# A change to a kernel

A Trainium2 kernel in raw Bass. Each change is traced through the code before it is run; then its result is given, and at the end why.

## The inputs

From the reference program:

~~~python
D_MODEL = 1024
BATCH = 1
SEQ = 256
DEPTH = 2
HEAD_DIM = 64
NSA_HEADS = 8
NSA_GROUPS = 2
CMP_BLOCK = 32
CMP_STRIDE = 16
CMP_HIDDEN = 256
SEL_BLOCK = 64
SEL_TOPK = 8
NSA_WINDOW = 512
SWA_HEADS = 8
SWA_GROUPS = 2
SWA_WINDOW = 128
FOX_HEADS = 8
FOX_GATE_BIAS = 3.0
Q_BLOCK = 128
REL_BUCKETS = 32
REL_MAX_DIST = 128
D_FF = 2816
N_BRANCH = 3
LN_EPS = 1e-5
DN_ALPHA = (2 * DEPTH) ** 0.25
DN_BETA = (8 * DEPTH) ** -0.25
W_A = NSA_HEADS * HEAD_DIM
KV_A = NSA_GROUPS * HEAD_DIM
W_B = SWA_HEADS * HEAD_DIM
KV_B = SWA_GROUPS * HEAD_DIM
W_C = FOX_HEADS * HEAD_DIM
D_IN = W_A + 6 * KV_A + 3 * NSA_HEADS + W_B + 2 * KV_B + 3 * W_C + FOX_HEADS
N_MIXERS = 2
SSD_D_INNER = 2 * D_MODEL
SSD_HEAD_DIM = 64
SSD_N_HEADS = SSD_D_INNER // SSD_HEAD_DIM
SSD_N_GROUPS = 4
SSD_HEADS_PER_GROUP = SSD_N_HEADS // SSD_N_GROUPS
SSD_D_STATE = 128
SSD_D_CONV = 4
SSD_CHUNK = 128
SSD_CONV_DIM = SSD_D_INNER + 2 * SSD_N_GROUPS * SSD_D_STATE
ATT_HEAD_DIM = 64
ROPE_THETA = 500000.0
def setup_inputs(seed=0):
    out = dict(first_inputs(seed))
    for name, value in second_inputs(seed + 1).items():
        if name != "x":
            out[name + "_2"] = value
    return out
def setup_inputs(seed=0):
    import zlib
    import numpy as np
    out = dict(_drawn_inputs(seed))
    spreads = {}
    factors = {'cmp_pe_k': 28.302,
     'cmp_pe_v': 5.167,
     'swa_sinks': 7.675,
     'fox_b_f': 39.64,
     'b_gate': 51.826,
     'ssd_conv_b_2': 3.151,
     'ssd_d_2': 30.103,
     'ssd_norm_w_2': 5.033,
     'moe_b_router_group_2': 18.366,
     'moe_b_router_expert_2': 6.492}
    for name, (base, spread) in spreads.items():
        noise = np.random.default_rng([zlib.crc32(name.encode()), seed]).standard_normal(out[name].shape)
        drawn = base * np.exp(spread * noise) if base else spread * noise
        out[name] = jnp.asarray(drawn.astype(out[name].dtype))
    for name, factor in factors.items():
        out[name] = (out[name] * factor).astype(out[name].dtype)
    return out
~~~

## The kernel

This version passes the check below. Parts that the changes do not touch are left out, as marked.

~~~python
from contextlib import ExitStack, contextmanager
import numpy as np
import concourse.bass as bass
from concourse import mybir
F32 = mybir.dt.float32
F32R = mybir.dt.float32r
I32 = mybir.dt.int32
ALU = mybir.AluOpType
ACT = mybir.ActivationFunctionType
AX = mybir.AxisListType.X
P = 128
D = 1024
S = 256
KT = D // P
TT = S // P
DEPTH = 2
HD = 64
SCALE = HD ** -0.5
NEG = -1e30
# ... lines 20 to 23 left out
ALPHA = (2 * DEPTH) ** 0.25
LN_EPS = 1e-5
NC_CMP = 15
RING = 8
# ... lines 28 to 32 left out
AHEAD = RING - 2
BODY = 4
UNITS = 3
# ... lines 36 to 42 stand in the diff
N_UNITS = 40
SLOTS = 64
class Signal:
    def __init__(self, sem, credit=0):
        self.sem = sem
        self.base = credit
        self.issued = credit
    def one(self):
        self.issued += 1
        return 1
    def at(self, n):
        return self.base + n
class Chain:
    def __init__(self, sem):
        self.sem = sem
# ... lines 58 to 62 left out
class WeightStream:
# ... lines 64 to 71 left out
        self.before = []
# ... lines 73 to 76 left out
        self.issued = 0
# ... lines 78 to 119 left out
    def issue(self, sp, upto):
        for pos in range(self.issued, min(upto, len(self.loads))):
            if self.before[pos] is not None and self.loads[pos]:
                sem, value = self.release[self.before[pos]]
                sp.wait_ge(sem, value)
            for into, src in self.loads[pos]:
                sp.dma_start(into(self.slot(pos)), src).then_inc(self.landed[self.key[pos]], 16)
        self.issued = max(self.issued, upto)
    def ready(self, eng, pos):
        eng.wait_ge(self.landed[self.key[pos]], self.value[pos])
class Units:
# ... lines 131 to 134 left out
        self.done = done
# ... lines 136 to 138 left out
    def add(self, pos, cut, shape, last=False):
# ... lines 140 to 152 left out
    def upper(self, act, n):
        if n >= self.limit:
            return
        pos, cut, _ = self.all[n]
# ... lines 157 to 159 left out
        act.activation(self.part(n, 0), cut(self.stream.slot(pos)), ACT.Copy).then_inc(self.upper_done, 1)
# ... lines 161 to 163 left out
        pos, cut, _ = self.all[n]
# ... lines 165 to 193 left out
def feature_products(c, pe, n, out, fresh=False):
    w = c.units.both(n)
    rows = c.units.all[n][2][1]
    pe.wait_ge(c.units.split, n + 1)
    steps = by_arrival() if fresh else [(k, of) for k in range(KT) for of in PARTS]
    for at, (k, (of_w, of_x)) in enumerate(steps):
# ... lines 200 to 290 left out
        self.ps = c.counted("router_logits_in_psum")
        self.kept = c.counted("router_logits_kept")
class ProjCounts:
    def __init__(self, c):
        def sem(name):
            return c.counted(f"mix_{name}")
        self.kept_act = sem("tiles_kept_by_scalar")
        self.kept_dve = sem("tiles_kept_by_vector")
# ... lines 299 to 305 left out
        self.cmp_hidden = sem("compress_hidden_kept")
        self.cmp_kept = sem("compressed_kept")
        self.log_f = sem("log_forget_steps")
        self.log_act = sem("log_forget_scalar_steps")
        self.decay_ps = sem("log_decays_in_psum")
        self.decays_kept = sem("log_decays_kept")
class Core:
    def __init__(self, nc, ctx, a, out):
# ... lines 314 to 318 left out
        def sb(name, shape, dtype=F32):
            return ctx.enter_context(nc.sbuf_tensor(name, shape, dtype))
# ... lines 321 to 326 left out
        self.E = sb("bias_tiles", [P, 17 * 384])
# ... lines 328 to 332 left out
        self.router_small = sb("router_constants", [P, SLOTS + 1 + 36 + DEPTH * 36])
        self.expert_norms = sb("expert_norm_params", [P, DEPTH * 2 * KT])
        self.router_w = sb("router_weights", [P, KT * 36])
        self.normT = sb("norm_params_transposed", [P, NORMS * 2 * KT])
        self.norms_done = 0
# ... lines 338 to 344 stand in the diff
        self.block_scope = None
        self.gates_dram = nc.dram_tensor("gates_scratch", [DEPTH, EXPERTS, S], F32, kind="Internal").ap()
        self.small = self.counted("small_loads_landed")
        self.setup_dve = self.counted("setup_vector_done")
        self.setup_pe = self.counted("setup_tensor_done")
        self.bias_landed = self.counted("bias_tiles_landed")
# ... lines 351 to 356 left out
        self.rows = self.counted("rows_scaled")
# ... lines 358 to 361 left out
        self.x_parts = self.counted("xT_parts_ready")
        self.bias_small = self.counted("bias_table_landed")
        self.const_landed = self.counted("constants_landed")
# ... lines 365 to 372 left out
        self.aux_pe = self.counted("aux_tensor_steps")
        self.aux_act = self.counted("aux_scalar_steps")
        self.aux_dve = self.counted("aux_vector_steps")
        self.stored = self.counted("stores_landed")
# ... lines 377 to 436 left out
        self.block = self.block_scope.enter_context(self.nc.Block())
    def next_stage(self):
        for s in self.counts:
            s.base = s.issued
# ... lines 441 to 445 left out
    def etake(self, n):
        v = self.E[:, self.etaken:self.etaken + n]
# ... lines 448 to 450 left out
def window(view, offset, dims):
    return bass.AP(view.tensor, view.offset + offset, [view.ap[0]] + dims)
def setup_stage(c):
    nc, a, ps, block = c.nc, c.a, c.ps, c.block
    c.taken = 0
# ... lines 456 to 462 stand in the diff
        sp.dma_start(c.x[:, :, :], a["x"][0].rearrange("(t p) n -> p t n", p=P)).then_inc(c.small.sem, 16)
        s.issue(sp, 2)
        s.issue(sp, 4)
        sp.dma_start(c.normT[:, :], a["c_norms"]).then_inc(c.const_landed.sem, 16)
# ... lines 467 to 473 stand in the diff
        for l in range(DEPTH):
            at = SLOTS + 37 + 36 * l
            sp.dma_start(small[:, at:at + 4], a["moe_b_router_group_2"][l].partition_broadcast(P)).then_inc(c.const_landed.sem, 16)
            sp.dma_start(small[:, at + 4:at + 36], a["moe_b_router_expert_2"][l].partition_broadcast(P)).then_inc(c.const_landed.sem, 16)
        s.issue(sp, RING)
        load_router(c, sp, 0)
        for l in range(DEPTH):
            for n, name in enumerate(("ln_g_2", "ln_b_2")):
                at = (2 * l + n) * KT
                sp.dma_start(c.expert_norms[:, at:at + KT].rearrange("p (h k) -> p h k", h=2),
                             a[name][l, 0].rearrange("(h p k) -> p h k", h=2, k=4)).then_inc(c.const_landed.sem, 16)
    @block.scalar
    def _(act):
        act.dma_start(c.ident[:, :], a["c_ident"]).then_inc(c.small.sem, 16)
        act.dma_start(rb[0:32, :], a["rel_bias"]).then_inc(c.bias_small.sem, 16)
        act.dma_start(onehot[0:32, :], a["c_onehot"]).then_inc(c.bias_small.sem, 16)
        act.dma_start(bmask[0:16, :], a["c_bmask"]).then_inc(c.bias_small.sem, 16)
        for n in range(UNITS):
            if n == 1:
                for t in range(TT):
                    act.wait_ge(c.setup_pe.sem, t + 1)
                    act.activation(c.xTp[0][:, :, t * P:(t + 1) * P], ps[:, 2 * t:2 * t + 2, :].rearrange("p b (k n) -> p (b k) n", k=4),
# ... lines 496 to 503 stand in the diff
        for t in range(TT):
            for k in range(KT):
                m = pe.transpose(ps[:, 2 * t + k // 4, (k % 4) * P:(k % 4 + 1) * P],
                                 c.x[:, t, k * P:(k + 1) * P], c.ident[:, :])
            m.then_inc(c.setup_pe.sem, 1)
        pe.wait_ge(c.bias_small.sem, 16 * 3)
        pe.matmul(ps[0:16, 7, :], rb[0:32, :], onehot[0:32, :], start=True, stop=True).then_inc(c.setup_pe.sem, 1)
    @block.vector
    def _(dve):
        dve.memset(c.ones[:, :], 1.0)
        for at, weight in ((2, 1.0), (3, 0.5)):
            dve.memset(c.tiny[:, at:at + 1], LN_EPS / weight ** 2)
        dve.memset(c.zeros[:, :], 0.0).then_inc(c.setup_dve.sem, 1)
        c.units.lower(dve, 0)
        for t in range(TT):
            dve.wait_ge(c.xT_hi.sem, 2 * t + 2)
            ins = dve.tensor_tensor(c.xTp[1][:, :, t * P:(t + 1) * P], ps[:, 2 * t:2 * t + 2, :].rearrange("p b (k n) -> p (b k) n", k=4),
                                    c.xTp[0][:, :, t * P:(t + 1) * P].bitcast(F32), ALU.subtract)
        ins.then_inc(c.x_parts.sem, 2)
        c.x_parts.issued += 2
        c.units.lower(dve, 1)
        dve.wait_ge(c.setup_pe.sem, 3)
# ... lines 526 to 566 stand in the diff
        self.units = []
        for n in range(D_FF // CHUNK):
            gate, up = s.add(col_piece(w1, n * CHUNK)), s.add(col_piece(w1, D_FF + n * CHUNK))
            down = s.add(row_piece(w2, n * CHUNK))
# ... lines 571 to 577 stand in the diff
    c.close_arena()
    with ExitStack() as scope:
        def sb(name, shape, dtype=F32R):
            return scope.enter_context(c.nc.sbuf_tensor(f"{name}_{c.lent}", shape, dtype))
        h_parts = [sb(f"hidden_{part}", [P, 2, S]) for part in ("upper", "lower")]
        hid = [sb(f"hidden_{b}", [P, S], F32) for b in range(2)]
# ... lines 584 to 591 stand in the diff
            finish_rows(c, pool, U[0] + 6)
        @block.tensor
        def _(pe):
            def hidden(n, half):
                m = 2 * n + half
                if m >= 4:
                    pe.wait_ge(c.h_full.sem, c.h_full.at(m - 3))
                for side in range(2):
                    feature_products(c, pe, U[6 * n + 2 * half + side], ps[:, 4 + m % 4, side * S:(side + 1) * S], fresh=(m == 0 and side == 0))
            def down(n, half, t, sides=(0, 1)):
                u = U[6 * n + 4 + half]
                w = c.units.both(u)
                if t == 0 and sides[0] == 0:
                    pe.wait_ge(c.units.split, u + 1)
                    pe.wait_ge(c.h_full.sem, c.h_full.at(2 * n + half + 1))
                for cols in sides:
                    for of_w, of_h in PARTS:
                        mm = pe.matmul(ps[:, 2 * t + cols, :], h_parts[of_h][:, half, t * P:(t + 1) * P], w[of_w][:, cols * 512:(cols + 1) * 512],
                                       start=(n == 0 and half == 0 and (of_w, of_h) == PARTS[0]),
                                       stop=(n == CHUNKS - 1 and half == 1 and (of_w, of_h) == PARTS[-1]))
                if t == 1 and sides[-1] == 1:
                    mm.then_inc(c.units.done, 1)
                return mm
            for n in range(CHUNKS):
                for half in range(2):
                    hidden(n, half)
                if n < CHUNKS - 1:
                    for half in range(2):
                        for t in range(TT):
                            down(n, half, t)
            for t, side in LAST_PARTS:
                for half in range(2):
                    mm = down(CHUNKS - 1, half, t, (side,))
                if (t, side) != LAST_PARTS[-1]:
                    mm.then_inc(c.acc.sem, c.acc.one())
        @block.scalar
        def _(act):
            for n in range(CHUNKS):
                for u in range(6):
                    if u in (1, 3):
                        m = 2 * n + u // 2
                        act.wait_ge(c.units.done, U[6 * n + u] + 1)
                        if m >= 2:
                            act.wait_ge(c.h_full.sem, c.h_full.at(m - 1))
# ... lines 636 to 641 stand in the diff
                    load_norm(act)
        @block.vector
        def _(dve):
            for n in range(CHUNKS):
                for u in range(6):
                    if u in (1, 3):
                        m, j = 2 * n + u // 2, u // 2
                        up = ps[:, 4 + m % 4, S:2 * S]
                        dve.wait_ge(c.sg_full.sem, c.sg_full.at(m + 1))
                        dve.tensor_tensor(h_parts[0][:, j, :], up, sg[m % 2][:, :], ALU.mult)
                        dve.tensor_tensor(hid[m % 2][:, :], up, sg[m % 2][:, :], ALU.mult).then_inc(c.h_hi.sem, c.h_hi.one())
                        dve.wait_ge(c.h_hi.sem, c.h_hi.at(m + 1))
                        dve.tensor_tensor(h_parts[1][:, j, :], hid[m % 2][:, :], h_parts[0][:, j, :].bitcast(F32),
                                          ALU.subtract).then_inc(c.h_full.sem, c.h_full.one())
                    if 6 * n + u < 6 * CHUNKS - 2:
                        c.units.lower(dve, U[6 * n + u] + UNITS)
    c.open_arena()
    done = parts_done(c, U[-1])
    c.next_stage()
    return done, [U[-2] + UNITS, U[-1] + UNITS]
def norm_loader(c, gamma, beta):
    def load(act):
        act.dma_start(c.norm[:, 0, :], gamma.partition_broadcast(P)).then_inc(c.norm_loaded.sem, 16)
        act.dma_start(c.norm[:, 1, :], beta.partition_broadcast(P)).then_inc(c.norm_loaded.sem, 16)
        c.norm_loaded.issued += 32
    return load
def norm_stage(c, weight, done, last=False, lead=(), upto=0, lent=False, router=False):
    nc, ps, block = c.nc, c.ps, c.block
    scratch = c.tiny[:, 64:112]
# ... lines 671 to 686 left out
    def _(sp):
        c.stream.issue(sp, upto)
        if last:
            for t in range(TT):
                for h in range(2):
                    sp.wait_ge(c.mix.sem, c.mix.at(2 * t + h + 1))
                    sp.dma_start(c.out[0, t * P:(t + 1) * P, h * 512:(h + 1) * 512], c.x[:, t, h * 512:(h + 1) * 512]).then_inc(c.stored.sem, 16)
            sp.wait_ge(c.stored.sem, c.stored.at(64))
# ... lines 695 to 700 stand in the diff
            dve.wait_ge(*done[t][h])
            ch.link(dve, dve.scalar_tensor_tensor(side(t, h), side(t, h), ALPHA / weight, ps[:, 2 * t + h, :], ALU.mult, ALU.add))
# ... lines 703 to 728 left out
        def lower(n):
# ... lines 730 to 734 left out
            if t == 1:
                ins.then_inc(c.x_parts.sem, c.x_parts.one())
        if c.rows.issued:
            dve.wait_ge(c.rows.sem, c.rows.issued)
        if last:
            dve.wait_ge(c.norm_loaded.sem, c.norm_loaded.issued)
# ... lines 741 to 744 left out
        else:
# ... lines 746 to 754 left out
            for n in lead[0:1]:
# ... lines 756 to 760 left out
                lower(n)
            for n in lead[1:]:
# ... lines 763 to 768 stand in the diff
        def normed(t, halves=(0, 1)):
            act.wait_ge(c.rstd.sem, c.rstd.at(t + 1))
            for h in halves:
                v = c.x[:, t, h * 512:(h + 1) * 512]
                act.activation(v, v, ACT.Identity, scale=st[:, t, 2:3], bias=st[:, t, 3:4]).then_inc(c.x_new.sem, c.x_new.one())
        def raw(t):
            act.wait_ge(c.xT_ps.sem, c.xT_ps.at(2 * t + 2))
            for k in range(4, KT):
                dst, src = out_of_psum(t, k)
                ins = act.activation(dst, src, ACT.Identity, scale=gT[:, k:k + 1], bias=gT[:, KT + k:KT + k + 1])
            ins.then_inc(c.xT_act.sem, c.xT_act.one())
        def upper(n):
            t, h = n % 2, n // 2
            sig = (c.xT_dve, c.xT_act)[h]
            act.wait_ge(sig.sem, sig.at(t + 1))
            act.activation(half(c.xTp[0], t, h), half(xT, t, h), ACT.Copy).then_inc(c.xT_hi.sem, c.xT_hi.one())
        deviation(0)
        if not last:
            if lent:
                act.wait_ge(*done[1][1])
            for n in lead[0:1]:
                c.units.upper(act, n)
            normed(0)
            if router:
                act.wait_ge(c.units.done, c.units.limit)
                act.wait_ge(R.landed.sem, R.landed.issued)
                act.activation(c.router_parts[0], c.router_w[:, :], ACT.Copy).then_inc(R.hi.sem, R.hi.one())
        deviation(1)
        if not last:
            normed(1, (0,))
            raw(0)
            upper(0)
            upper(2)
            upper(1)
            raw(1)
            upper(3)
            for n in lead[1:]:
                c.units.upper(act, n)
    @block.tensor
    def _(pe):
        if not last:
            for t in range(TT):
                keep_clock(c, pe, CLOCK_ROWS[t])
                for k in range(KT):
                    if k % 4 == 0:
                        ready = c.x_last.at(1) if t and k else c.x_new.at(2 * t + k // 4 + 1)
                        pe.wait_ge((c.x_last if t and k else c.x_new).sem, ready)
                    m = pe.transpose(ps[:, 4 + 2 * t + k // 4, (k % 4) * P:(k % 4 + 1) * P],
                                     c.x[:, t, k * P:(k + 1) * P], c.ident[:, :])
                    if k % 4 == 3:
                        m.then_inc(c.xT_ps.sem, c.xT_ps.one())
            keep_clock(c, pe, CLOCK_PARTS, 0)
# ... lines 821 to 824 left out
def finish_rows(c, pool, later=0):
    if c.rows_pending:
        pool.wait_ge(c.xT_ps.sem, c.xT_ps.issued)
# ... lines 828 to 830 left out
        for which, op in ((0, ALU.mult), (1, ALU.add)):
            for t in range(TT):
                ins = pool.tensor_tensor(c.x[:, t, :], c.x[:, t, :], c.norm[:, which, :], op)
            ins.then_inc(c.rows.sem, c.rows.one())
            if which == 0:
                pool.wait_ge(c.rows.sem, c.rows.issued)
# ... lines 837 to 917 left out
def mix_projection_stage(c, plan, b, l):
    nc, s, a, ps, block = c.nc, c.stream, c.a, c.ps, c.block
# ... lines 920 to 933 left out
    def _(sp):
        sp.wait_ge(c.x_parts.sem, c.x_parts.at(0))
        for dst, src in with_small:
            sp.dma_start(dst, src).then_inc(c.small.sem, 16)
        s.issue(sp, plan.proj_end + AHEAD)
    @block.gpsimd
    def _(pool):
        finish_rows(c, pool, plan.cmp[0] + 6)
    @block.tensor
    def _(pe):
# ... lines 944 to 966 left out
        def turn_compressed():
            pe.wait_ge(K.cmp_hidden.sem, K.cmp_hidden.at(1))
# ... lines 969 to 973 left out
        def close_compressed():
            s.ready(pe, plan.cw2)
            w2 = s.slot(plan.cw2).rearrange("p (v j n) -> p v j n", v=16, j=2)
            pe.wait_ge(K.cmp_hidden.sem, K.cmp_hidden.at(2))
# ... lines 978 to 982 left out
            for g in range(2):
                for j in range(2):
# ... lines 985 to 993 stand in the diff
            elif g == GF + 4:
                pe.wait_ge(K.gf_kept.sem, K.gf_kept.at(1))
            elif KV + 4 <= g < KV + 7:
                pe.wait_ge(K.kv_kept.sem, K.kv_kept.at(2 * (g - 4 - KV) + 2))
            elif g >= QUERIES + 4:
                pe.wait_ge(K.kept_act.sem, K.kept_act.at(4 + g - 4 - QUERIES + 1))
# ... lines 1000 to 1020 left out
    def _(act):
        ch = c.act_chain
        for g in range(TILES):
# ... lines 1024 to 1027 left out
            if g == CMP:
                for par, of in ((0, 0), (0, 1), (1, 0), (1, 1)):
                    act.activation(z2[64 * par:64 * par + 64, :].rearrange("p (v g n) -> p v g n", v=2, g=2)[:, :, of, :],
                                   o[64 * of:64 * of + 64, :].rearrange("p (v n r) -> p v r n", v=2, r=2)[:, :, par, :], ACT.Copy
                                   ).then_inc(K.kept_act.sem, K.kept_act.one())
            elif KV <= g < KV + 3:
                i = g - KV
                act.activation(b["kT"][:, i, :], o[:, 0:S], ACT.Copy).then_inc(K.kv_kept.sem, K.kv_kept.one())
                act.activation(b["vT"][i], o[:, S:2 * S], ACT.Copy).then_inc(K.kv_kept.sem, K.kv_kept.one())
            elif QUERIES <= g < VALUES:
                i = g - QUERIES
                dst = b["qT"][:, 2 * i:2 * i + 2, :] if g < KEYS else b["kT"][:, 3 + 2 * (g - KEYS):5 + 2 * (g - KEYS), :]
                act.activation(dst, o.rearrange("p (j n) -> p j n", j=2), ACT.Copy).then_inc(K.kept_act.sem, K.kept_act.one())
            if g == KV + 1:
                act.wait_ge(K.log_f.sem, K.log_f.at(1))
                ch.link(act, act.activation(b["lt"][:, 1, :, :], b["lt"][:, 1, :, :], ACT.Exp, scale=-1.0))
                act.activation(b["lt"][:, 1, :, :], b["lt"][:, 1, :, :], ACT.Ln, bias=c.ones[:, 0:1]).then_inc(K.log_act.sem, K.log_act.one())
                for t in range(TT):
                    ins = act.activation(b["G"][:, 1 - t, :], b["gf"][:, t, 0:24], ACT.Sigmoid)
                ins.then_inc(K.log_act.sem, K.log_act.one())
            if g == COMPRESS + 1:
# ... lines 1049 to 1052 left out
                ins.then_inc(K.cmp_hidden.sem, K.cmp_hidden.one())
            if g == TURN + 1:
# ... lines 1055 to 1061 left out
                ins.then_inc(K.cmp_hidden.sem, K.cmp_hidden.one())
    @block.vector
    def _(dve):
        ch = c.dve_chain
        for g in range(TILES):
# ... lines 1067 to 1071 left out
            if g == CMP:
                dve.wait_ge(c.small.sem, c.small.at(64))
                dve.wait_ge(K.kept_act.sem, K.kept_act.at(4))
# ... lines 1075 to 1092 left out
            elif g >= VALUES:
                i = g - VALUES
                dve.tensor_copy(b["vc"][:, :, i * CHUNK:(i + 1) * CHUNK], o.rearrange("p (t n) -> p t n", t=2)).then_inc(K.kept_dve.sem, K.kept_dve.one())
# ... lines 1096 to 1099 left out
            if g == KV + 2:
                dve.wait_ge(K.log_act.sem, K.log_act.at(1))
# ... lines 1102 to 1116 left out
    def __init__(self, acc, k, values, bias, first=True, last=True, cmp=False, sink=None, fox=None, gate=None):
# ... lines 1118 to 1120 left out
        self.bias = bias
# ... lines 1122 to 1140 left out
def heads_stage(c, plan, b, l, load_norm, rounded):
    nc, s, ps = c.nc, c.stream, c.ps
# ... lines 1143 to 1148 left out
        at, n = SLOTS_AT[slot]
# ... lines 1150 to 1156 left out
    P_ = c.proj
    m_parts = [rounded[:, at:at + 8 * S].rearrange("p (f n) -> p f n", f=8) for at in (0, 12 * S)]
    if True:
        block = c.block
        @block.sync
        def _(sp):
            s.issue(sp, plan.end + AHEAD)
        @block.tensor
        def _(pe):
# ... lines 1166 to 1243 left out
            pe.wait_ge(P_.kept_act.sem, P_.kept_act.issued - 1)
            gate_half(0)
            for sig in (P_.kept_act, P_.kept_dve, P_.kv_kept, P_.v_rows, P_.cmp_kept, P_.decays_kept):
                pe.wait_ge(sig.sem, sig.issued)
# ... lines 1248 to 1294 left out
        def _(act):
            def exps(n):
# ... lines 1297 to 1304 left out
                if p.sink is not None:
                    for h in range(2):
                        ins = act.activation(b["es"][0][:, 2 * h:2 * h + 2], b["least"][n % 2][:, 2 * h:2 * h + 2], ACT.Exp,
                                             bias=b["sinks"][:, 0, p.sink[h]:p.sink[h] + 1])
                ins.then_inc(K.exps.sem, K.exps.one())
            def keep_gate(m):
# ... lines 1311 to 1314 left out
                act.activation(gates[:, m, :], ps[:, 7 - m % 2, 0:S], ACT.Identity, bias=b["bgate"][:, m:m + 1]).then_inc(K.gate_kept.sem, K.gate_kept.one())
# ... lines 1316 to 1325 left out
            for n in range(N):
# ... lines 1327 to 1334 left out
                if n == 1:
                    act.wait_ge(K.cmp_pt_ps.sem, K.cmp_pt_ps.at(1))
                    act.activation(b["cmp_pT"], ps[:, 2, :].rearrange("p (g n) -> p g n", g=2), ACT.Copy).then_inc(K.cmp_probsT.sem, K.cmp_probsT.one())
# ... lines 1338 to 1344 left out
            for q in range(4):
                act.wait_ge(K.merged.sem, K.merged.at(18 + 2 * q))
                act.activation(m_parts[0][:, 2 * q:2 * q + 2, :], mT[:, 2 * q:2 * q + 2, :], ACT.Copy).then_inc(K.m_upper.sem, K.m_upper.one())
# ... lines 1348 to 1350 left out
        def _(dve):
            ch = c.dve_chain
            def logits(n):
                p = pairs[n]
                dve.wait_ge(K.scores.sem, K.scores.at(n + 1))
                for h in range(2):
                    for slot in range(2):
# ... lines 1358 to 1360 left out
                        dve.tensor_tensor_reduce(part(b["s"][n % 2][h], slot), part(ps[:, h, :], slot), c.E[:, at:at + SLOTS_AT[slot][1]],
                                                 -SCALE, top, ALU.add, ALU.min, b["least"][n % 2][:, j:j + 1]).then_inc(K.logits.sem, K.logits.one())
# ... lines 1363 to 1384 left out
            def cmp_logits():
                dve.wait_ge(K.cmp_scores.sem, K.cmp_scores.at(1))
                for g in range(2):
                    for slot in range(2):
                        n = KEYS_CMP[slot]
                        bias = window(c.E[:, :], 4 * g * S + slot * P + 31, [[S, 4], [16, n]])
# ... lines 1391 to 1396 left out
            def cmp_probs():
# ... lines 1398 to 1406 left out
                gv = bass.AP(b["G"].tensor, b["G"].offset, [b["G"].ap[0], [3, 8], [24, 2]])
                ch.link(dve, dve.scalar_tensor_tensor(r2, r2, 1e30, gv, ALU.min, ALU.mult))
# ... lines 1409 to 1416 stand in the diff
            dve.tensor_scalar(g0, g0, c.tiny[:, 0:1], None, ALU.mult)
            logits(0)
# ... lines 1419 to 1464 left out
    done = parts_done(c, plan.out[-1])
# ... lines 1466 to 1515 left out
        self.rows = heads.cmp_scores
# ... lines 1517 to 1530 left out
def ssd_programs(c, plan, load_norm, rounded, over):
    nc, s, ps, a = c.nc, c.stream, c.ps, c.a
# ... lines 1533 to 1562 left out
    if True:
        block = c.block
        @block.sync
        def _(sp):
            sp.wait_ge(c.x_parts.sem, c.x_parts.at(0))
            for dst, src in ((cols, a["c_ssd"]), (dtb, a["ssd_dt_bias_2"][0].partition_broadcast(P)),
                             (alog, a["ssd_a_log_2"][0].partition_broadcast(P))):
                sp.dma_start(dst, src).then_inc(c.small.sem, 16)
            s.issue(sp, plan.end + AHEAD + 4)
        @block.gpsimd
        def _(pool):
            finish_rows(c, pool, plan.dt + 6)
        @block.tensor
        def _(pe):
# ... lines 1577 to 1591 left out
            def rows(i):
                if i % 4 == 0:
                    pe.wait_ge(K.conv_act.sem, K.conv_act.at(3 + i // 4))
                if i:
                    pe.wait_ge(K.rows.sem, K.rows.at(i))
# ... lines 1597 to 1599 left out
            def outputs(i):
                pe.wait_ge(K.scores.sem, K.scores.at(i + 1))
                pe.wait_ge(K.rows.sem, K.rows.at(i + 1))
# ... lines 1603 to 1622 left out
            m.then_inc(c.aux_pe.sem, c.aux_pe.one())
            for n in range(1, 4):
                conv_input(n)
            pe.wait_ge(c.aux_dve.sem, c.aux_dve.at(3))
# ... lines 1627 to 1631 left out
            m.then_inc(c.aux_pe.sem, c.aux_pe.one())
# ... lines 1633 to 1641 left out
            pe.wait_ge(c.aux_dve.sem, c.aux_dve.at(4))
# ... lines 1643 to 1673 left out
        def _(act):
# ... lines 1675 to 1688 left out
            def upper_rows(g):
                act.wait_ge(K.normed.sem, K.normed.at(g + 1))
                act.activation(y_parts[0][:, 4 * g:4 * g + 4, :], zT[:, 4 * g:4 * g + 4, :], ACT.Copy).then_inc(K.y_upper.sem, K.y_upper.one())
# ... lines 1692 to 1703 left out
            act.wait_ge(c.aux_dve.sem, c.aux_dve.at(1))
            ch.link(act, act.activation(dt1, dt1, ACT.Exp, scale=-1.0))
            act.activation(alog, alog, ACT.Exp).then_inc(c.aux_act.sem, c.aux_act.one())
            act.activation(dt1, dt1, ACT.Ln, bias=c.ones[:, 0:1]).then_inc(c.aux_act.sem, c.aux_act.one())
# ... lines 1708 to 1716 left out
            act.wait_ge(c.aux_dve.sem, c.aux_dve.at(4))
            for i in range(PAIRS):
# ... lines 1719 to 1740 left out
                if i % 2 == 1:
                    act.wait_ge(c.units.done, plan.z[i] + 1)
                    act.activation(zT[:, i - 1:i + 1, :], ps[:, Z_BANK, :].rearrange("p (j n) -> p j n", j=2), ACT.Copy).then_inc(K.z.sem, K.z.one())
# ... lines 1744 to 1752 left out
            if rows_pending:
                act.wait_ge(c.rows.sem, c.rows.issued)
# ... lines 1755 to 1883 left out
    done = parts_done(c, plan.out[-1])
# ... lines 1885 to 1923 left out
def moe_programs(c, plan, l, load_norm, rounded):
    nc, s, ps, a = c.nc, c.stream, c.ps, c.a
# ... lines 1926 to 1931 left out
    at = [0]
# ... lines 1933 to 1939 left out
    x_parts = [rtake(2 * D).rearrange("p (t n) -> p t n", t=2) for _ in range(2)]
# ... lines 1941 to 1948 left out
    bias = c.router_small[:, SLOTS + 37 + 36 * l:SLOTS + 73 + 36 * l]
# ... lines 1950 to 1993 left out
    if True:
        block = c.block
        @block.sync
        def _(sp):
            def refill(n, g=None):
                at = used0 + n - PLACES + 1
                sp.wait_ge(s.used, at if g is None else g * (GROUP * TURN) + at)
                into, src = plan.source(n % TURN, n // TURN, g)
                sp.dma_start(into(s.piece(n % PLACES)), src).then_inc(s.landed[n % PLACES], 16)
            sp.wait_ge(c.std.sem, c.std.at(0))
            s.issue(sp, p0 + PLACES - 2)
            sp.wait_ge(R.ps.sem, R.ps.at(1))
            s.issue(sp, p0 + PLACES)
            if l + 1 < DEPTH:
                sp.wait_ge(R.split.sem, R.split.at(0))
                load_router(c, sp, l + 1)
            for n in range(PLACES, GROUP * TURN):
                refill(n)
            with sp.Fori(1, TURNS // GROUP) as g:
                for n in range(GROUP * TURN):
                    refill(n, g)
            s.issue(sp, plan.end + AHEAD)
# ... lines 2016 to 2157 left out
                    def at(q):
                        return (r * TURN + q) % PLACES
# ... lines 2160 to 2196 left out
        def _(act):
            def tokens_out(m, half, cols=slice(0, 2 * PAIR)):
                act.wait_ge(K.gathered, half + 1 + (0 if m == 0 and cols.start == 0 else 2 * m + 2))
                for k in range(4 * half, 4 * half + 4):
                    ins = act.activation(xe[m % 2][:, k, cols], gathered_banks(m, half).rearrange("p b (k n) -> p (b k) n", k=2)[:, k % 4, cols], ACT.Identity,
                                         scale=gamma[:, k:k + 1], bias=beta[:, k:k + 1])
# ... lines 2203 to 2259 left out
        def _(dve):
# ... lines 2261 to 2315 left out
            dve.tensor_scalar(c.over[0:1, 0:1], most[0:1, 2:3], float(SLOTS), None, ALU.is_ge).then_inc(c.aux_dve.sem, c.aux_dve.one())
            dve.wait_ge(c.xT_ps.sem, c.xT_ps.issued)
            dve.wait_ge(c.norm_loaded.sem, rows_pending)
            for which, op in ((0, ALU.mult), (1, ALU.add)):
                for t in range(TT):
                    ins = dve.tensor_tensor(c.x[:, t, :], c.x[:, t, :], c.norm[:, which, :], op)
                ins.then_inc(c.rows.sem, c.rows.one())
                if which == 0:
                    dve.wait_ge(c.rows.sem, c.rows.at(1))
            dve.wait_ge(c.aux_pe.sem, c.aux_pe.at(4))
            dve.tensor_copy(gT[0:32, :], ps[0:32, TURNED, S:2 * S])
            do(dve.tensor_copy(turnT[0:64, :], ps[0:64, TURNED, :]))
            dve.tensor_tensor(turnT[32:64, S:2 * S], ps[32:64, TURNED, S:2 * S], turnT[32:64, S:2 * S].bitcast(F32), ALU.subtract).then_inc(c.aux_dve.sem, c.aux_dve.one())
            def packed():
                dve.wait_ge(c.aux_dve.sem, c.aux_dve.at(8))
# ... lines 2331 to 2372 left out
    done = [[(c.acc.sem, c.acc.at(2 * h + t + 1)) for h in range(2)] for t in range(TT)]
# ... lines 2374 to 2386 left out
        for kind, g, m in self.order:
# ... lines 2388 to 2408 left out
def dilated_mixer(c, plan, load_norm):
    nc, s, ps, a = c.nc, c.stream, c.ps, c.a
# ... lines 2411 to 2443 left out
    def tiles(p):
        kind, g, m = plan.order[p]
# ... lines 2446 to 2448 left out
        at, n = ((0, S), (3 * S, P))[slot]
# ... lines 2450 to 2458 left out
    if True:
        block = c.block
        @block.sync
        def _(sp):
            sp.wait_ge(c.x_parts.sem, c.x_parts.at(0))
            for dst, src in ((pos_i, a["positions_2"][0].partition_broadcast(P)), (rotm, a["c_rot"]), (masks, a["c_dilated"])):
                sp.dma_start(dst, src).then_inc(c.small.sem, 16)
            s.issue(sp, plan.end + AHEAD)
# ... lines 2467 to 2557 left out
        def _(act):
# ... lines 2559 to 2576 left out
            for p, units in enumerate(plan.units):
                kind, g, m = plan.order[p]
                for j, n in enumerate(units):
                    c.units.upper(act, n + UNITS)
                    if j == 1:
# ... lines 2582 to 2589 left out
                        act.activation(dst, src, ACT.Copy).then_inc(K.pieces.sem, K.pieces.one())
# ... lines 2591 to 2596 left out
            act.wait_ge(c.rows.sem, c.rows.at(2))
# ... lines 2598 to 2601 left out
        def _(dve):
            ch = c.dve_chain
            def angles():
                dve.wait_ge(c.small.sem, c.small.at(48))
                dve.wait_ge(c.x_parts.sem, c.x_parts.at(0))
# ... lines 2607 to 2628 left out
            def logits(n):
# ... lines 2630 to 2633 left out
                for h in range(2):
                    for slot in range(2):
# ... lines 2636 to 2640 left out
                        dve.tensor_tensor_reduce(logits_of(i, h, slot, g), ps[:, h, at:at + keys], masks[:, g, slot * P:slot * P + keys],
                                                 -SCALE, top, ALU.add, ALU.min, least[i % 2][:, j:j + 1]).then_inc(K.logits.sem, K.logits.one())
# ... lines 2643 to 2650 left out
            def finish_rows_step(which):
                if which == 0:
                    dve.wait_ge(c.xT_ps.sem, c.xT_ps.issued)
                    dve.wait_ge(c.norm_loaded.sem, rows_pending)
                else:
                    dve.wait_ge(c.rows.sem, c.rows.at(1))
                for t in range(TT):
                    ins = dve.tensor_tensor(c.x[:, t, :], c.x[:, t, :], c.norm[:, which, :], (ALU.mult, ALU.add)[which])
                ins.then_inc(c.rows.sem, c.rows.one())
# ... lines 2660 to 2683 left out
    done = [[(c.acc.sem, c.acc.at(2 * t + h + 1)) for h in range(2)] for t in range(TT)]
    c.next_stage()
    return done
def build(nc, a, out):
    with ExitStack() as ctx:
        c = Core(nc, ctx, a, out)
        plans = []
        for l in range(DEPTH):
# ... lines 2692 to 2694 left out
        c.units.limit = len(c.units.all)
        dil, moe1 = DilatedPlan(c), MoePlan(c, 1)
        c.barrier()
# ... lines 2698 to 2707 stand in the diff
            norm_stage(c, 0.5, done, lead=lead)
        done = ssd_mixer(c, ssd, norm_loader(c, a["ln_g_2"][0, 0], a["ln_b_2"][0, 0]))
        norm_stage(c, 1.0, done, router=True)
        done = moe_stage(c, moe0, 0, norm_loader(c, a["ln_g_2"][0, 1], a["ln_b_2"][0, 1]))
        first = c.units.limit
        c.units.limit = len(c.units.all)
        norm_stage(c, 1.0, done, lead=[first, first + 1, first + 2], lent=True)
        done = dilated_mixer(c, dil, norm_loader(c, a["ln_g_2"][1, 0], a["ln_b_2"][1, 0]))
        norm_stage(c, 1.0, done, router=True)
        done = moe_stage(c, moe1, 1, norm_loader(c, a["ln_g_2"][1, 1], a["ln_b_2"][1, 1]))
        norm_stage(c, 1.0, done, last=True)
        return c
def t5_bucket(dist):
    n = np.maximum(dist, 0)
    ratio = np.log(np.maximum(n, 1).astype(np.float32) / np.float32(16)) / np.float32(np.log(128 / 16))
    large = 16 + (ratio * 16).astype(np.int32)
    return np.where(n < 16, n, np.minimum(large, 31))
def constants():
# ... lines 2726 to 2739 stand in the diff
    d = 128 + np.arange(P)[:, None] - np.arange(384)[None]
    k["c_causal"] = np.where(d[:, 0:S] >= 0, 0, NEG / SCALE).astype(f)
    k["c_dilated"] = np.stack([np.where((d >= 0) & (d % r == 0) & (d <= 128 * r), 0, NEG) for r in (1, 4, 16)], 1).astype(f)
    rot = np.zeros((P, P), f)
# ... lines 2744 to 2748 left out
    inv = (f(500000.0) ** (-np.arange(0, 16, 2, dtype=f) / f(16))).astype(f)
    p = np.arange(P) % 64
    k["c_cols"] = np.stack([(np.arange(P) >= 31).astype(f), np.where(p < 16, inv[p % 8], 0).astype(f)], 1)
    k["c_iota"] = np.concatenate([np.tile(np.arange(SLOTS, dtype=f), (P, 1)), (np.arange(P) % SLOTS)[:, None].astype(f)], 1)
    first = np.concatenate([8 - np.arange(4), 64 - np.arange(32)]).astype(f)
    k["c_first"] = np.tile(first, (P, 1))
    return k
_DIRECT = ["x", "rel_bias", "ln1_g", "ln1_b", "ffn1_w1", "ffn1_w2", "w_in", "cmp_k_w1", "cmp_k_w2", "cmp_v_w1",
# ... lines 2757 to 2761 left out
def lay_out(inputs):
# ... lines 2763 to 2765 left out
    rows = [inputs[n + p][l] for l in range(DEPTH) for n in ("ln1", "ln2", "ln3") for p in ("_g", "_b")]
# ... lines 2767 to 2786 left out
~~~

## The check

Each version is built for the chip and then run in the instruction-level simulator with its race detector on. The run must end, and the outputs must be finite and agree with the reference within bounds. A version can fail by a data race, a semaphore race, a deadlock, NaN or inf, wrong values, a read of memory that it has not written, or a refusal by the build. The simulator fills memory that was never written with NaN and refuses most reads of bytes that still belong to an earlier tile.

## Change 1, to the kernel above

~~~diff
--- before.py
+++ after.py
@@ -36,7 +36,8 @@
 UNIT = SLOT // 2
 ARENA = 13856
 CLOCK_ROWS, CLOCK_PARTS, CLOCK_ROUTER = (512, 512), 1024, (1024, 2560, 512, 512)
-CONSTANTS = 7 + 4 * DEPTH
+CONSTANTS = 6 + 4 * DEPTH
+SKEW = 384
 NORMS = 10
 SSD_T = 16
 XBC_T = 24
@@ -338,7 +339,7 @@
         self.taken = 0
         self.etaken = 0
         self.ps = ctx.enter_context(nc.psum_tensor("ps", [P, 8, 512], F32))
-        self.scratch = nc.dram_tensor("bias_scratch", [16, 512], F32, kind="Internal").ap()
+        self.scratch = nc.dram_tensor("bias_scratch", [16, P * SKEW], F32, kind="Internal").ap()
         self.over = ctx.enter_context(nc.sbuf_tensor("slots_overrun", [1, 1], I32))
         self.lent = 0
         self.rows_pending = 0
@@ -456,7 +457,7 @@
     rb = c.take(16)
     onehot = c.take(512)
     bmask = c.take(512)
-    brow = c.E[:, 0:512]
+    brow = bias_rows(c)
     s = c.stream
     @block.sync
     def _(sp):
@@ -467,7 +468,6 @@
         sp.dma_start(bias_tile(c, 16), a["c_causal"]).then_inc(c.const_landed.sem, 16)
         sp.dma_start(c.tri[:, :, :], a["c_tri"]).then_inc(c.const_landed.sem, 16)
         sp.dma_start(c.tiny[:, 0:2], a["c_cols"]).then_inc(c.const_landed.sem, 16)
-        sp.dma_start(flip_matrix(c), a["c_flip"]).then_inc(c.const_landed.sem, 16)
         small = c.router_small
         sp.dma_start(small[:, 0:SLOTS + 1], a["c_iota"]).then_inc(c.const_landed.sem, 16)
         sp.dma_start(small[:, SLOTS + 1:SLOTS + 37], a["c_first"]).then_inc(c.const_landed.sem, 16)
@@ -496,8 +496,6 @@
                                    ACT.Copy).then_inc(c.xT_hi.sem, 2)
                     c.xT_hi.issued += 2
             c.units.upper(act, n)
-        act.wait_ge(c.setup_dve.sem, 2)
-        act.dma_start(c.scratch, brow[0:16, :]).then_inc(c.stored.sem, 16)
     @block.tensor
     def _(pe):
         pe.wait_ge(c.small.sem, 16 * 2)
@@ -526,41 +524,21 @@
         dve.tensor_tensor(brow[0:16, :], ps[0:16, 7, :], bmask[0:16, :], ALU.add).then_inc(c.setup_dve.sem, 1)
         c.units.lower(dve, 2)
     c.small.issued += 32
-    c.stored.issued += 16
     c.next_stage()
 def bias_tile(c, h):
     return c.E[:, h * S:(h + 1) * S]
-def flip_matrix(c):
-    return c.E[:, 17 * S + 2048:17 * S + 2048 + P]
+def bias_rows(c):
+    return c.E[:, 0:512]
+def store_bias_rows(c, act):
+    rows = bias_rows(c)[0:16, 0:SKEW]
+    act.wait_ge(c.setup_dve.sem, 2)
+    act.dma_start(c.scratch.rearrange("h (p n) -> h p n", p=P),
+                  bass.AP(rows.tensor, rows.offset, [rows.ap[0], [0, P], [1, SKEW]])).then_inc(c.stored.sem, 16)
+    c.stored.issued += 16
 def load_bias_tiles(c, sp):
     E_v = c.E[:, 0:16 * S].rearrange("p (h n) -> p h n", h=16)
     sp.wait_ge(c.stored.sem, 16)
-    sp.dma_start(E_v, bass.AP(c.scratch.tensor, 0, [[1, P], [512, 16], [1, S]])).then_inc(c.bias_landed.sem, 16)
-def flip_bias_stage(c):
-    block = c.block
-    flip = flip_matrix(c)
-    N_TILES = 16
-    @block.tensor
-    def _(pe):
-        pe.wait_ge(c.x_parts.sem, c.x_parts.at(0))
-        pe.wait_ge(c.bias_landed.sem, 16)
-        pe.wait_ge(c.const_landed.sem, 16 * CONSTANTS)
-        for h in range(N_TILES):
-            if h >= 8:
-                sig = (c.aux_dve, c.aux_act)[h % 2]
-                pe.wait_ge(sig.sem, sig.at(h // 2 - 3))
-            pe.matmul(c.ps[:, h % 8, 0:S], flip, bias_tile(c, h), start=True, stop=True).then_inc(c.aux_pe.sem, c.aux_pe.one())
-    @block.vector
-    def _(dve):
-        for h in range(0, N_TILES, 2):
-            dve.wait_ge(c.aux_pe.sem, c.aux_pe.at(h + 1))
-            dve.tensor_scalar(bias_tile(c, h), c.ps[:, h % 8, 0:S], 1 / SCALE, None, ALU.mult).then_inc(c.aux_dve.sem, c.aux_dve.one())
-    @block.scalar
-    def _(act):
-        for h in range(1, N_TILES, 2):
-            act.wait_ge(c.aux_pe.sem, c.aux_pe.at(h + 1))
-            act.activation(bias_tile(c, h), c.ps[:, h % 8, 0:S], ACT.Copy, scale=1 / SCALE).then_inc(c.aux_act.sem, c.aux_act.one())
-    c.next_stage()
+    sp.dma_start(E_v, bass.AP(c.scratch.tensor, P - 1, [[SKEW - 1, P], [P * SKEW, 16], [1, S]])).then_inc(c.bias_landed.sem, 16)
 class FfnPlan:
     def __init__(self, c, w1, w2):
         s = c.stream
@@ -571,7 +549,8 @@
             self.units += [c.units.add(pos, *column_unit(j), last=(j == 1)) for j in range(2) for pos in (gate, up)]
             self.units += [c.units.add(down, *row_unit(j), last=(j == 1)) for j in range(2)]
         self.end = len(s.loads)
-def ffn_stage(c, plan, load_norm, load_first=None):
+BIAS_AT = 4
+def ffn_stage(c, plan, load_norm, bias=False):
     ps, s, block = c.ps, c.stream, c.block
     CHUNKS = D_FF // CHUNK
     U = plan.units
@@ -584,8 +563,9 @@
         sg = [sb(f"silu_{b}", [P, S], F32) for b in range(2)]
         @block.sync
         def _(sp):
-            if load_first:
-                load_first(c, sp)
+            if bias:
+                s.issue(sp, BIAS_AT * 3 + AHEAD)
+                load_bias_tiles(c, sp)
             s.issue(sp, plan.end + AHEAD)
         @block.gpsimd
         def _(pool):
@@ -636,6 +616,8 @@
                         act.activation(sg[m % 2][:, :], ps[:, 4 + m % 4, 0:S], ACT.Silu).then_inc(c.sg_full.sem, c.sg_full.one())
                     if 6 * n + u < 6 * CHUNKS - 2:
                         c.units.upper(act, U[6 * n + u] + UNITS)
+                if n == BIAS_AT and bias:
+                    store_bias_rows(c, act)
                 if n == 5:
                     if c.rows.issued:
                         act.wait_ge(c.rows.sem, c.rows.issued)
@@ -695,6 +677,7 @@
     @block.vector
     def _(dve):
         ch = c.dve_chain
+        dve.wait_ge(c.const_landed.sem, 16 * CONSTANTS)
         def side(t, h):
             return c.x[:, t, h * 512:(h + 1) * 512]
         def sums(t, h):
@@ -763,6 +746,7 @@
                 c.units.lower(dve, n)
     @block.scalar
     def _(act):
+        act.wait_ge(c.const_landed.sem, 16 * CONSTANTS)
         def deviation(t):
             act.wait_ge(c.stat.sem, c.stat.at(t + 1))
             act.activation(st[:, t, 1:2], mv[:, t, 1:2], ACT.Sqrt, bias=eps).then_inc(c.std.sem, c.std.one())
@@ -985,9 +969,7 @@
                     mm = pe.matmul(ps[:, 2, 64 + g * HD:64 + (g + 1) * HD], b["hidR"][:, j, g, :, :].rearrange("p k n -> p (k n)"),
                                    w2[:, 1, j, :], start=(j == 0), stop=(j == 1))
             mm.then_inc(K.cmp_ps.sem, K.cmp_ps.one())
-        if c.aux_act.issued:
-            pe.wait_ge(c.aux_act.sem, c.aux_act.issued)
-            pe.wait_ge(c.aux_dve.sem, c.aux_dve.issued)
+        pe.wait_ge(c.const_landed.sem, 16 * CONSTANTS)
         for g in range(TILES):
             if g == CMP + 4:
                 pe.wait_ge(K.kept_act.sem, K.kept_act.at(4))
@@ -1409,8 +1391,10 @@
                 for g in range(2):
                     ins = dve.tensor_tensor(pv[g], pv[g], spread(rv[g], NC_CMP), ALU.mult)
                 ins.then_inc(K.cmp_probs.sem, K.cmp_probs.one())
-            for sig in (P_.log_act, P_.kept_act, P_.kept_dve, P_.cmp_hidden, c.rows, c.aux_act):
+            for sig in (P_.log_act, P_.kept_act, P_.kept_dve, P_.cmp_hidden, c.rows):
                 dve.wait_ge(sig.sem, sig.issued)
+            dve.wait_ge(c.bias_landed.sem, 16)
+            dve.wait_ge(c.const_landed.sem, 16 * CONSTANTS)
             dve.memset(b["cmp_p"].rearrange("p g s i n -> p (g s i n)"), 0.0)
             dve.memset(b["cmp_s"][:, :, :, 1, KEYS_CMP[1]:NC_CMP].rearrange("p g i n -> p (g i) n"), NEG / SCALE)
             g0 = bass.AP(b["G"].tensor, b["G"].offset + 24, [b["G"].ap[0], [3, 8]])
@@ -2698,10 +2682,8 @@
         ctx.callback(lambda: c.block_scope.close())
         setup_stage(c)
         for l, (ffn1, mix, ffn2) in enumerate(plans):
-            done, lead = ffn_stage(c, ffn1, norm_loader(c, a["ln1_g"][l], a["ln1_b"][l]), load_bias_tiles if l == 0 else None)
+            done, lead = ffn_stage(c, ffn1, norm_loader(c, a["ln1_g"][l], a["ln1_b"][l]), bias=(l == 0))
             norm_stage(c, 0.5, done, lead=lead)
-            if l == 0:
-                flip_bias_stage(c)
             done, lead = token_mix(c, mix, l, norm_loader(c, a["ln2_g"][l], a["ln2_b"][l]))
             norm_stage(c, 1.0, done, lead=lead)
             done, lead = ffn_stage(c, ffn2, norm_loader(c, a["ln3_g"][l], a["ln3_b"][l]))
@@ -2726,14 +2708,13 @@
     f = np.float32
     k = {}
     k["c_ident"] = np.eye(P, dtype=f)
-    k["c_flip"] = np.eye(P, dtype=f)[::-1].copy()
     dist = 255 - np.arange(512)
     onehot = np.zeros((32, 512), f)
     onehot[t5_bucket(dist), np.arange(512)] = 1
-    k["c_onehot"] = onehot * (dist >= 0)
+    k["c_onehot"] = onehot * (dist >= 0) * f(1 / SCALE)
     bmask = np.zeros((16, 512), f)
-    bmask[:, dist < 0] = NEG
-    bmask[8:, dist >= 128] = NEG
+    bmask[:, dist < 0] = NEG / SCALE
+    bmask[8:, dist >= 128] = NEG / SCALE
     k["c_bmask"] = bmask
     tok = np.arange(S)
     k["c_tri"] = (tok[:, None] <= tok[None]).astype(f).reshape(TT, P, S).transpose(1, 0, 2).copy()
~~~

### Trace

1. Hunks in order.
 - `CONSTANTS` 15 to 14; new `SKEW = 384`.
 - DRAM `scratch` grows to `[16, 49152]` F32.
 - `brow` becomes `bias_rows(c)`, still `c.E[:, 0:512]`.
 - The `c_flip` load leaves `const_landed`.
 - The scalar wait on `setup_dve` and its store leave setup.
 - `c.stored.issued += 16` moves into `store_bias_rows`. The load gets a skewed source. `flip_bias_stage` goes, and its `aux_*` increments with it.
 - `ffn_stage` takes `bias`; `BIAS_AT = 4`. Sync issues the loads up to position 17, then the bias load, then the rest. Scalar stores after chunk 4.
 - `norm_stage` vector and scalar programs wait on `const_landed`.
 - Projection tensor program: the aux waits become a `const_landed` wait. Heads vector program: `aux_act` becomes `bias_landed` and `const_landed`.
 - `c_onehot` and `c_bmask` are scaled by `1 / SCALE`.

2. The count. Printed increments on `const_landed`: `normT`, `c_causal`, `c_tri`, `c_cols`, `c_iota`, `c_first` make 6. Each of two layers adds two router biases and two expert norms, making 8. The total is 14, so 224 is reached. All 14 are issued by sync in setup, ahead of any FFN wait. `next_stage` sets `s.base = s.issued`, while these waits are absolute, so later calls pass at once. The count agrees.

3. Does the skew give the old tile? The store writes flat index i of head h with `row[i mod 384]`. The load reads 127 + 383p + j = 384p + (127 - p + j).
 - p=0, j=0: row[127]. p=0, j=255: row[382].
 - p=64, j=10: 127 + 24512 + 10 = 24649 = 384*64 + 73, so row[73].
 - p=127, j=0: 48768 = 384*127, so row[0]. p=127, j=255: 49023, below 49152.

 The residue stays in 0..382, so no line wraps. The old path loaded row[p + j] and reversed p, giving row[127 - p + j]. These are equal.

4. The scale. The old evacuation multiplied by `1 / SCALE` = 8. Now 8 sits in the one-hot entries, and the mask holds -8e30, finite in F32. The sum `ps + bmask` is 8 times the old row, and 8 is a power of two. Tile 16, `c_causal`, already carried `NEG / SCALE` and was outside `N_TILES = 16`, so its scale is untouched.

5. Legality and written bytes. The store source is `[rows.ap[0], [0, P], [1, SKEW]]`: 16 partitions, 128 repeats, 384 elements. The destination view is 16 x 128 x 384, each element named once. The Trainium skill's DMA page allows a source to repeat and objects only to a destination that does. The outer dim is 16, so the copy uses 16 engines with about 128 runs of 1536 bytes each, far below 65,535 descriptors. The load has 128 x 16 x 256 on both sides, last dim contiguous. `brow[0:16, :]` is written over 512 columns by the vector add, so columns 0..383 exist, and all 49152 scratch elements per head are written before the load. No operand fails.

6. Order of the row. Vector writes `brow` with `.then_inc(c.setup_dve.sem, 1)`, the second such increment after the `zeros` memset. Scalar waits for 2, then issues the store with +16 on `stored`. Sync runs `sp.wait_ge(c.stored.sem, 16)` before overwriting `E[:, 0:4096]`, which includes `brow`. Only one DMA has incremented `stored` by then, so 16 means the whole transfer landed. This orders the scratch read after its write, and the E overwrite after the row is read. The final norm waits `stored.at(64)` with base 16, and `issued` was still raised once. These close together.

7. Can sync and scalar wait on each other? With 11 chunks, chunk n uses positions 3n, 3n+1, 3n+2. Sync issues positions 0..17 first.
 - n=0: scalar prepares units up to 5 + 3 = 8, chunk 1 gate and up, positions 3 and 4.
 - n=4, u=5: unit 29 + 3 = 32, chunk 5's second gate unit, position 15.

 Nothing ahead of the store needs a position above 17. Position 17 is to reuse a ring slot eight back, position 9 (chunk 3's gate), whose use does not depend on `stored`; the construction of `before` is left out. After the store, unit 36 needs position 18, which sync issues once `stored` reaches 16. The store itself waits only on setup. No cycle exists.

8. What else did the removed scalar wait order? In setup it held scalar until the vector had read `bmask` and PSUM bank 7. Could scalar now write over `bmask` in the lent arena? `rb`, `onehot`, `bmask` take columns 0..15, 16..527, 528..1039. The FFN buffers, in printed order, are `h_parts` 0..1023, `hid` 1024..1535, `sg` 1536..2047, taking the lent space from its start. Scalar writes `sg`, past 1040. Columns under `bmask` are written by vector, after its own earlier read in a strict FIFO. Columns under `rb` and `onehot` are written after `sg_full`, which follows `units.done`, incremented by tensor matmuls after the bias matmul. The allocator's code is left out, but these sizes leave no overlap.

9. Bank 7. The setup matmul writes it and the vector add reads it. Tensor next writes bank 7 at m = 3 (n=1, half=1), unit 8, after `pe.wait_ge(c.units.split, 9)`. Split counts above 2 need `c.units.lower(dve, 2)` and later, which stand behind the `brow` add on the vector queue. The PSUM page states that the vector queue is strict FIFO, so the bank is free. Scalar reads bank 7 only after unit 9 is done.

10. Readers after the removed stage. Bias tiles are read through `c.E` by vector in `logits` and `cmp_logits`; the new `dve.wait_ge(c.bias_landed.sem, 16)` stands before `logits(0)`. That semaphore has one DMA. `c.tri` and the causal tile are constants: tensor waits 224 before its tile loop, vector before `logits(0)`, and both vector and scalar already in the first norm. The old flip results were vector and scalar writes; both are gone, so dropping the `aux_act` wait leaves no producer unwaited.

11. PSUM between norm and projection. The flip stage used all eight banks and placed itself between them. Layer 1 ran the same two stages without it, its aux waits then being on already-met counts, so the norm's banks 4..7 were ordered there by the stages' own waits. The printed `aux` waits use `at`, relative to `base`, so the missing increments shift none of them. Uses in omitted lines cannot be checked.

12. Weighing. Address map, scale, counts, store-load order and the ring prefix all close. The riskiest new access is the load over `E[:, 0:4096]` while `brow` is the store's source; `sp.wait_ge(c.stored.sem, 16)` closes it. Next is the arena reuse without the early scalar wait, closed by the column arithmetic. No fault is left, and the forecast is a pass, with residual doubt in omitted uses of the flip region, the arena and the aux counters.

Verdict before the run: it passes the check (chance of passing: 85 in 100).

### Result

The version failed with a data race.

~~~text
RaceCondition: Single-core race (core 0)
WRITE(hidden_0_1) without proper synchronization with prior op READ(arena_0) which is DVE instruction #9, but this WRITE is only synchronized with DVE instructions through #8.
Prior Instruction I-129 : DVE TensorTensor wait:S[setup_tensor_done]>=3 out=[dt.float32@bias_tiles_set:[[6528, 16], [1, 512]]] in=[dt.float32@ps_set+3584:[[4096, 16], [1, 512]], dt.float32@arena_0_set+528:[[13856, 16], [1, 512]]] op=AluOpType.add  update:S[setup_vector_done]++1
Current Instruction I-1904 : DVE TensorTensor out=[dt.float32@hidden_0_1_set:[[256, 128], [1, 256]]] in=[dt.float32@ps_set+2304:[[4096, 128], [1, 256]], dt.float32@silu_0_1_set:[[256, 128], [1, 256]]] op=AluOpType.mult  update:S[hidden_upper_part_ready]++1
~~~

## Trying a fix

The message pairs the WRITE of `hidden_0_1`, which is `hid[0]`, with vector instruction #9, the `brow` add. That add reads `bmask` at arena columns 528..1039; `hid[0]` takes 1024..1279, so 16 columns overlap. The first `sg_full` count follows `units.done` of 2 and so split unit 1, likely #8. Nothing there covers #9, and step 8's queue order is not a completion wait. The removed scalar `act.wait_ge(c.setup_dve.sem, 2)` stood before the first SiLU and carried #9's completion to vector through `sg_full`; in its new place it comes after chunk 4. A repair by ordering needs a wait that covers the add's completion, or an explicit drain, before the first write of `hid`. The vector queue is the place, since vector writes every lent buffer over `bmask`; scalar's store then keeps its new place.

~~~diff
--- before.py
+++ after.py
@@ -524,4 +524,5 @@
         dve.tensor_tensor(brow[0:16, :], ps[0:16, 7, :], bmask[0:16, :], ALU.add).then_inc(c.setup_dve.sem, 1)
         c.units.lower(dve, 2)
+        dve.wait_ge(c.setup_dve.sem, 2)
     c.small.issued += 32
     c.next_stage()
~~~

The second `setup_dve` increment belongs to the add that reads `bmask`, so every later vector write into the lent arena follows its completion. The wait stands behind both incrementing instructions on its own queue, so it cannot deadlock, and it adds no count. Bank 7 is covered by the split counts after unit 2. What remains is a second fault that this race hid, in the skewed store, the bias load or a left-out user of the removed scalar order. That weighs little. Chance of passing: 86 in 100.

The patched version passed the check.

The run confirms that one vector wait on `setup_dve` orders the read of `bmask` before the arena writes; it was not run on a chip. For the check the patch cures the fault. The added wait needs only the add to be done, not the unit queued behind it, and takes back no part of the change. Scalar's old wait, put back in setup, would mend it too by the old route, untested.

## Why change 1 failed

The rule that decides the case comes from the checker's message: program order on the vector engine does not count as synchronization, so a later vector write over bytes that an earlier vector instruction reads needs a wait or an explicit drain that covers that read's completion. Before the change, scalar's setup wait, passed on to vector by the Silu increment, supplied it. The Trainium skill's VectorE page measures stale data between two vector instructions for a read after a write, with no wait and nothing between them; here the write follows the read, and other vector work stands between.

On a chip. Only the checker objects to this; by the code and the pages no harm to the result on a chip follows (not run).

The trace in hindsight. Step 8 is where the trace fails. It asked the right question about the removed scalar wait, then closed it with "Columns under `bmask` are written by vector, after its own earlier read in a strict FIFO." The printed kernel hints otherwise: vector waits on its own increments, as in `dve.wait_ge(c.h_hi.sem, c.h_hi.at(m + 1))` after its own `hid` write, there for a read after a write. Following `sg_full` back for m = 0 shows no count that needs the add to have completed.

Step 8's closing "no overlap" also contradicts its own columns: `hid` 1024..1535 crosses 1024..1039, and `hidden_lower`, 512..1023, lies wholly under `onehot` and `bmask`. Step 12 repeats the closure as "closed by the column arithmetic". Step 9 leans on FIFO too, but its pair waits on `split` 9, an increment issued after the add, and the patched version passes with it as it stands.

To carry over. When a wait is moved later on one engine, trace which other engines learned of a completion through it, including the engine that made the increment. For a buffer reused on the same engine, look for a wait covering the earlier read rather than resting on queue order.
